# A change to a kernel

A Trainium2 kernel in Tile. Each change is traced through the code before it is run; then its result is given, and at the end why.

## The inputs

From the reference program:

~~~python
D_MODEL = 1024
BATCH = 1
SEQ = 256
DEPTH = 1
HEAD_DIM = 64
N_HEADS_FOX = 8
N_HEADS_DIL = 8
D_FOX = N_HEADS_FOX * HEAD_DIM
D_DIL = N_HEADS_DIL * HEAD_DIM
D_MIX = D_FOX + D_DIL
D_PROJ = 3 * D_FOX + 3 * D_DIL + N_HEADS_FOX
DIL_PATTERNS = ((128, 1), (512, 4), (2048, 16))
BLOCK = 128
ROPE_THETA = 10000.0
N_GROUPS = 4
EXPERTS_PER_GROUP = 8
N_EXPERTS = N_GROUPS * EXPERTS_PER_GROUP
TOP_K_INNER = 2
D_EXPERT = 512
EPS = 1e-6
NEG = -1e30
FORGET_BIAS_INIT = 3.0
DEPTH_2 = 2
GRID_W = 64
CTX_LEN = 256
N_DIFF_HEADS = 6
DIFF_HEAD_DIM = 64
DIFF_V_DIM = 2 * DIFF_HEAD_DIM
N_FOURIER_GROUPS = 4
FOURIER_GROUP_DIM = 64
ATTN_QK_W = N_DIFF_HEADS * 2 * DIFF_HEAD_DIM
ATTN_V_W = N_DIFF_HEADS * DIFF_V_DIM
FOURIER_W = N_FOURIER_GROUPS * FOURIER_GROUP_DIM
EVEN_IN_W = 2 * ATTN_QK_W + ATTN_V_W + FOURIER_W
EVEN_MIX_W = ATTN_V_W + FOURIER_W
CONV_K = 3
N_EXPERTS_2 = 16
EC_CAPACITY_FACTOR = 2
D_EXPERT_2 = 1024
ROPE_BASE = 10000.0
Q_BLOCK = 128
N_ODD = DEPTH_2 // 2
def setup_inputs(seed=0):
    out = dict(first_inputs(seed))
    for name, value in second_inputs(seed + 1).items():
        if name != "x":
            out[name + "_2"] = value
    return out
def setup_inputs(seed=0):
    import zlib
    import numpy as np
    out = dict(_drawn_inputs(seed))
    spreads = {}
    factors = {'q_norm_fox': 4.823,
     'k_norm_fox': 3.163,
     'q_norm_dil': 2.936,
     'k_norm_dil': 3.381,
     'out_norm_fox': 2.724,
     'out_norm_dil': 3.616,
     'b_router_group': 8.0,
     'b_router_expert': 4.656,
     'norm_mix_2': 5.848,
     'norm_ffn_2': 6.842,
     'attn_q_norm_2': 8.0,
     'attn_k_norm_2': 8.0,
     'lam_q1_2': 3.204,
     'lam_k1_2': 3.01,
     'lam_q2_2': 4.155,
     'lam_k2_2': 3.607,
     'attn_subln_2': 8.0}
    for name, (base, spread) in spreads.items():
        noise = np.random.default_rng([zlib.crc32(name.encode()), seed]).standard_normal(out[name].shape)
        drawn = base * np.exp(spread * noise) if base else spread * noise
        out[name] = __import__('jax').numpy.asarray(drawn.astype(out[name].dtype))
    for name, factor in factors.items():
        out[name] = (out[name] * factor).astype(out[name].dtype)
    return out
~~~

## The kernel

This version passes the check below. Parts that the changes do not touch are left out, as marked.

~~~python
import math
from contextlib import ExitStack
import numpy as np
import concourse.bass as bass
import concourse.tile as tile
from concourse import mybir
from concourse._compat import with_exitstack
F32 = mybir.dt.float32
I32 = mybir.dt.int32
F32R = mybir.dt.float32r
BF16 = mybir.dt.bfloat16
AF = mybir.ActivationFunctionType
# ... lines 13 to 18 left out
RING = 6
RING2 = 2
CTX = (13, 15, 17, 18, 21, 22, 25, 26)
class Pack:
    def __init__(self):
        self.at, self.parts, self.n = {}, [], 0
    def add(self, name, a):
        a = np.asarray(a).reshape(128, -1)
        self.at[name] = (self.n, self.n + a.shape[1])
        self.parts.append(a)
        self.n += a.shape[1]
# ... lines 30 to 109 left out
BIG = ["x", "w_in", "w_out", "w_gate", "w_up", "w_down", "ctx_2", "ada_w_2", "attn_w_in_2", "attn_w_out_2",
       "conv_w_in_2", "conv_w_out_2", "moe_w_gate_2", "moe_w_up_2", "moe_w_down_2"]
def flow(units):
    live = []
    for u in units:
        next(u, None)
        live = [g for g in live if not next(g, True)]
        live.append(u)
    while live:
        live = [g for g in live if not next(g, True)]
def chain(units):
    last = iter(())
    for product, finish in units:
        next(product, None)
        for _ in last:
            pass
        for _ in product:
# ... lines 127 to 129 left out
    for _ in last:
        pass
class Stream:
# ... lines 133 to 135 left out
    def add(self, key, *srcs):
        self.plan.append((key, srcs))
# ... lines 138 to 140 left out
    def pump(self, upto=None):
        while self.at < (upto or len(self.plan)):
# ... lines 143 to 152 left out
            for src in srcs:
                n = math.prod(src.shape[1:])
                v = t[:, a:a + n]
                if len(srcs) > 1 and src.shape[1] == 8:
                    v = t.rearrange("p (a b) -> p a b", a=8)[:, :, a // 8:(a + n) // 8]
                elif len(src.shape) == 4:
                    v = v.rearrange("p (a b c) -> p a b c", a=src.shape[1], b=src.shape[2])
                else:
                    v = v.rearrange("p (a b) -> p a b", a=src.shape[1])
# ... lines 162 to 164 left out
    def take(self, key, a=8):
        return self.tiles[key].rearrange("p (a b) -> p a b", a=a)
    def done(self, *keys):
# ... lines 168 to 171 left out
class Net:
    def __init__(self, ctx, tc, I, packs, out, dbg=None):
        self.packs = packs
        self.ctx, self.tc, self.nc, self.I, self.out = ctx, tc, tc.nc, I, out
# ... lines 176 to 207 left out
    def rstd(self, ms, shape, more=None):
        nc, sm = self.nc, self.sm
        r = sm.tile(shape, F32, tag="rs_r", name="rs_r")
# ... lines 211 to 214 left out
        nc.gpsimd.tensor_tensor(r, r, self.mhalf.to_broadcast(shape), op=ALU.pow)
        return r
    def norm_T(self, src, xh, dst, G, SH, ps, tag, bufs, chunks=(0, 1)):
# ... lines 218 to 250 left out
    def staged(self, src, wk):
        t = [wk.tile([128, 512], F32R, tag=f"w{n}", name=f"w{n}", bufs=3) for n in "hl"]
        v = t
        if len(src.shape) == 3:
            v = [x.rearrange("p (a b) -> p a b", a=src.shape[1]) for x in t]
# ... lines 256 to 261 left out
    def product(self, w, lhs, nk, outs, wk, every):
        for k in range(nk):
            p = self.staged(w(k), wk)
            self.three(outs, [lhs(k, c) for c in range(2)], [p, p], k == 0, k == nk - 1)
            if (k + 1) % every == 0 and k + 1 < nk:
                yield
# ... lines 268 to 311 left out
    def plan(self):
        I, add = self.I, self.st.add
        def ada(l, v):
            src = I["ada_w_2"][l].rearrange("(p k) f -> p k f", k=8)
            for hf in range(2):
                f0 = v * 1024 + hf * 512
                add(("ada", l, v, hf), src[:, :, f0:f0 + 512])
        def out(name, w):
            w = w.rearrange("(k p) d -> p k d", p=128)
            for i in range(2):
                add((name, i), w[:, 4 * i:4 * i + 4, :])
        win = I["w_in"][0].rearrange("(p k) f -> p k f", k=8)
        def in1(col):
            w = win[:, :, col:col + 512]
            add(("in1", col), *((w[:, 0:4], w[:, 4:8]) if col == 512 else (w,)))
        for col in (512, 0, 1024):
            in1(col)
        ada(0, 0)
        in1(2048)
        ada(0, 1)
        in1(1536)
        in1(2560)
        out("out1", I["w_out"][0])
        ada(0, 2)
        ada(0, 3)
        win2 = I["attn_w_in_2"][0].rearrange("(p k) f -> p k f", k=8)
        for e in range(32):
            add(("g", 0, e), I["w_gate"][0, e].rearrange("(p k) f -> p k f", k=8))
            add(("u", 0, e), I["w_up"][0, e].rearrange("(p k) f -> p k f", k=8))
            add(("d", 0, e), I["w_down"][0, e].rearrange("(n p c) d -> p n c d", n=2, c=2))
            i = CTX.index(e) // 2 - 1 if e in CTX and CTX.index(e) % 2 == 0 else -1
            if i >= 0:
                add(("ctx", i), win2[:, :, 768 + 512 * i:1280 + 512 * i])
        ada(0, 4)
# ... lines 346 to 354 stand in the diff
        win3 = I["conv_w_in_2"][0].rearrange("(p k) f -> p k f", k=8)
        for q in range(2):
            for n in (1, 2, 0):
                f0 = n * 1024 + q * 512
                add(("in3", n, q), win3[:, :, f0:f0 + 512])
            ada(1, 3 + q)
        out("out3", I["conv_w_out_2"][0])
        ada(1, 5)
        self.plan_moe2(1)
    def plan_moe2(self, l):
        I = self.I
        for e in range(16):
            for n, name in (("g", "moe_w_gate_2"), ("u", "moe_w_up_2")):
                w = I[name][l, e].rearrange("(p k) f -> p k f", k=8)
# ... lines 369 to 376 stand in the diff
        self.sm = ctx.enter_context(tc.tile_pool(name="sm", bufs=3))
        self.st = Stream(nc, ctx.enter_context(tc.tile_pool(name="ring", bufs=RING)), RING)
        self.plan()
        x = self.x = cp.tile([128, 2, 1024], F32, name="x")
        self.new_xh()
        kp = cp.tile([128, self.packs["p"].n], F32, name="kp")
        nc.sync.dma_start(x[:, 0], I["x"][0, 0:128])
        nc.sync.dma_start(kp[:, 0:136], I["k_p"][:, 0:136])
        nc.sync.dma_start(x[:, 1], I["x"][0, 128:256])
        P = self.P = self.packed("p", kp)
        self.kp = kp
        self.ident, self.tris, self.ones = P("ident"), P("tris"), P("ones")
        self.mod = {}
        self.cnt16 = cp.tile([128, 2, 128], BF16, name="cnt16")
        self.mhalf = cp.tile([128, 1], F32, name="mhalf")
        nc.gpsimd.memset(self.mhalf, -0.5)
        self.iota32 = cp.tile([128, 32], F32, name="iota32")
        nc.gpsimd.iota(self.iota32, pattern=[[1, 32]], base=-1000, channel_multiplier=0,
                       allow_small_or_imprecise_dtypes=True)
        self.iota4 = cp.tile([128, 4, 32], F32, name="iota4")
        nc.gpsimd.iota(self.iota4, pattern=[[0, 4], [1, 32]], base=-1000, channel_multiplier=0,
# ... lines 398 to 414 left out
    def ada(self, *a):
        for _ in self.ada_unit(*a):
            pass
    def ada_unit(self, l, v, wk, ps, tag, ptag, on_pe, bufs=2, wait=0, pbufs=2, row=None):
# ... lines 419 to 423 left out
        for hf in range(2):
            w = self.st.take(("ada", l, v, hf))
            r = row[:, hf * 512:hf * 512 + 512]
# ... lines 427 to 437 left out
            self.st.done(("ada", l, v, hf))
        for _ in range(1 + wait):
            yield
# ... lines 441 to 467 left out
    def gate_rows(self, l, v, g, ps, tag, bufs=2):
# ... lines 469 to 478 left out
    def add_gated(self, b, gate, c, hf):
        nc = self.nc
        xs = self.x[:, c, hf * 512:hf * 512 + 512]
        nc.vector.tensor_tensor(b, b, gate[:, hf * 512:hf * 512 + 512], op=ALU.mult)
        nc.vector.tensor_tensor(xs, b, xs, op=ALU.add)
    def mixer1(self):
        nc, tc, I = self.nc, self.tc, self.I
        with ExitStack() as cx:
# ... lines 487 to 492 left out
            st = self.st
            st.pump(1)
            nc.sync.dma_start(ka, I["k_a"])
            st.pump(2)
            nc.sync.dma_start(self.kp[:, 136:], I["k_p"][:, 136:])
            nc.sync.dma_start(kb, I["k_b"])
            st.pump()
# ... lines 500 to 510 left out
            self.norm_T(lambda c: self.x[:, c, :], lambda c: self.xh[:, c], tuple(hT), self.P("g_mix"), None, ps, "pj", 4)
# ... lines 512 to 536 left out
            def banks():
                return [ps.tile([128, 512], F32, tag="pj", name="pj_ps", bufs=4) for _ in range(2)]
            def product(col, b, every):
                w = st.take(("in1", col))
                yield from self.product(lambda k: w[:, k, :], self.columns(hT), 8, b, wk, every)
                st.done(("in1", col))
            def fox_post(col, b):
# ... lines 544 to 553 left out
                yield
                dst = fqT if q else fkT
                for c in range(2):
                    for hq in range(2):
                        t = ps.tile([128, 4, 128], F32, tag="tp", name="ext_ps")
# ... lines 559 to 565 left out
            def dil_post(col, b, wait=0):
# ... lines 567 to 571 left out
                for _ in range(1 + wait):
                    yield
                for c in range(2):
                    t = ps.tile([128, 4, 128], F32, tag="tp", name="dil_ps")
# ... lines 576 to 584 left out
            def value_post(col, b):
                for c in range(2):
                    self.evac((vf if col == 1024 else vd)[:, c, :], b[c])
                yield
            def unit(col, post, every, *a):
                b = banks()
                yield from product(col, b, every)
                yield from post(col, b, *a)
            def pair(col, post, every=8):
                b = banks()
                return product(col, b, every), post(col, b)
# ... lines 596 to 598 left out
            def head(h, wait=1):
                j, dil = h // 2, h >= 8
                qT, kT = (dqT[:, h - 8, :], dkT[:, j - 4, :]) if dil else (fqT[:, h, :], fkT[:, h, :])
                v, mask = (vd, lncnt) if dil else (vf, causal)
                v = v[:, :, h % 8 * 64:h % 8 * 64 + 64]
                sc = ps.tile([128, 512], F32, tag="pj", name="sc_ps", bufs=4)[:, 0:384]
                nc.tensor.matmul(sc[:, 0:256], qT[:, 128:256], kT, start=True, stop=True)
                nc.tensor.matmul(sc[:, 256:384], qT[:, 0:128], kT[:, 0:128], start=True, stop=True)
                s = wk.tile([128, 384], F32, tag="s", name="s", bufs=3)
                nm = sm.tile([128, 2], F32, tag="nm", name="nm")
                l = sm.tile([128, 2], F32, tag="l", name="l")
                for i, (a, b) in enumerate(((0, 256), (256, 384))):
                    nc.vector.tensor_tensor_reduce(out=s[:, a:b], in0=sc[:, a:b], in1=mask[:, a:b], scale=-1.0,
                                                   scalar=3e38, op0=ALU.add, op1=ALU.min, accum_out=nm[:, i:i + 1])
                    nc.scalar.activation(s[:, a:b], s[:, a:b], AF.Exp, bias=nm[:, i:i + 1], scale=-1.0,
                                         accum_out=l[:, i:i + 1])
                nc.vector.reciprocal(l, l)
                for i, (a, b) in enumerate(((0, 256), (256, 384))):
                    nc.vector.tensor_scalar(s[:, a:b], s[:, a:b], l[:, i:i + 1], None, op0=ALU.mult)
                for _ in range(wait):
                    yield
                t = ps.tile([128, 384], F32, tag="tp", name="pT_ps")
                for i, a in enumerate((256, 0, 128)):
                    nc.tensor.transpose(t[:, i * 128:i * 128 + 128], s[:, a:a + 128], self.ident)
                pT = wk.tile([128, 384], F32, tag="pT", name="pT", bufs=1)
                self.evac(pT, t)
                yield
                o = av[h % 2 * 64:h % 2 * 64 + 64, :]
                nc.tensor.matmul(o, v[:, 0, :], pT[:, 0:256], start=True, stop=False)
                nc.tensor.matmul(o[:, 128:256], v[:, 1, :], pT[:, 256:384], start=False, stop=True)
                if h % 2:
                    hi, lo = (t[:, j % 4, :] for t in oT[j // 4])
                    nc.scalar.activation(hi, av, AF.Copy, scale=gout[:, j:j + 1])
                    nc.vector.scalar_tensor_tensor(lo, av, gout[:, j:j + 1], hi.bitcast(F32), op0=ALU.mult,
                                                   op1=ALU.subtract)
# ... lines 634 to 649 stand in the diff
                    rs[g] = self.rstd(ss, [128, 2])
                for c in range(2):
                    xs = self.x[:, c, hf * 512:hf * 512 + 512]
                    nc.vector.scalar_tensor_tensor(xs, b[c], rs[g][:, c:c + 1], xs, op0=ALU.mult, op1=ALU.add)
                if hf:
                    st.done(("out1", g))
            none = lambda: iter(())
            chain([pair(512, fox_post), pair(0, fox_post, 4), pair(1024, value_post, 4)])
            self.conditions()
            rt = self.rope_tables(c1, wk, cos, sin, (K("gdq"), K("gdk")), 1, "rt")
            lam_init = 0.8 - 0.6 * math.exp(-0.3 * 0)
            a0 = self.packs["a"].at["lam_q1_2"][0]
            lp = wk.tile([128, 2, 64], F32, tag="s", name="lp", bufs=3)
            nc.gpsimd.tensor_tensor(lp.rearrange("p a d -> p (a d)"), ka[:, a0:a0 + 128], ka[:, a0 + 128:a0 + 256],
                                    op=ALU.mult)
            le = sm.tile([128, 2], F32, name="le")
            nc.vector.tensor_reduce(out=le, in_=lp, axis=AX.X, op=ALU.add)
            nc.scalar.activation(le, le, AF.Exp)
            self.nlam = self.cp.tile([128, 1], F32, name="nlam")
            nc.vector.tensor_tensor(self.nlam, le[:, 1:2], le[:, 0:1], op=ALU.subtract)
            nc.vector.tensor_scalar(self.nlam, self.nlam, -lam_init, None, op0=ALU.add)
            self.subln = self.cp.tile([128, 1], F32, name="subln")
            nc.vector.tensor_scalar(self.subln, self.P("subln"), 1.0 - lam_init, None, op0=ALU.mult)
            oT[0] = [c1.tile([128, 4, 256], F32R, tag="ext", name="oTf", bufs=2) for _ in range(2)]
            dkT = c1.tile([128, 4, 256], F32, tag="dk", name="dkT")
            flow([ada(0), unit(2048, dil_post, 2, 2), head(0), head(1), head(2), ada(1), head(3), head(4), head(5), head(6),
                  head(7)])
            dqT = c1.tile([128, 8, 256], F32, tag="fq", name="dqT")
            nc.gpsimd.memset(dqT, 0.0)
            o1 = c1.tile([128, 8, 256], F32R, tag="fk", name="oTd")
# ... lines 680 to 686 stand in the diff
        self.dump("x1", self.x)
    def router(self, ps, hT, cols):
        nc = self.nc
        n = sum(w(0).shape[1] for w in cols)
        b = ps.tile([128, 2, n], F32, tag="a", name="rt_ps", bufs=3)
        for c in range(2):
            a = 0
            for w in cols:
                m = w(0).shape[1]
                for k in range(8):
                    nc.tensor.matmul(b[:, c, a:a + m], hT(k)[:, c * 128:c * 128 + 128], w(k),
                                     start=k == 0, stop=k == 7)
                a += m
        return b
    def half_T(self, wk):
        t = [wk.tile([128, 4, 256], F32, tag="xgT", name="hTh") for _ in range(2)]
        return lambda k: t[k // 4][:, k % 4, :]
    def experts(self, ne, F, posm, comb, G, SH, tiles, wk, ps, y, hook=None, gate=None):
        nc = self.nc
        Fh = F // 2
        nch = Fh // 128
        xgT = None
        for e in range(ne):
# ... lines 710 to 724 left out
            wg, wu, wd, done = tiles(e)
            sl = (e % 4) * 32
            gu = ps.tile([128, Fh], F32, tag="a", name="gu_ps", bufs=3)
            for k in range(8):
                for j in range(4):
                    w = (wu if j < 2 else wg)(k)
# ... lines 731 to 733 left out
            done("g")
            h = wk.tile([64, nch, 128], F32, tag="h", name="h")
            hs = wk.tile([64, Fh], F32, tag="hs", name="hs")
            nc.scalar.activation(hs, gu[64:128, :], AF.Silu)
            nc.vector.tensor_tensor(h, gu[0:64, :].rearrange("p (m c) -> p c m", c=nch),
                                    hs.rearrange("p (m c) -> p c m", c=nch), op=ALU.mult)
            wt = ps.tile([128, 512], F32, tag="t", name="t_ps", bufs=1)
            for c in range(2):
                wdup = wk.tile([128, 128], F32, tag="wdup", name="wdup", bufs=4)
                nc.vector.tensor_scalar(wdup, self.iota4.rearrange("p j s -> p (j s)"), posm[:, c, e:e + 1],
                                        comb[:, c, e:e + 1], op0=ALU.is_equal, op1=ALU.mult)
                nc.tensor.transpose(wt[:, c * 128:c * 128 + 128], wdup, self.ident)
            WT = wk.tile([128, 256], F32, tag="WT", name="WT")
            self.evac(WT, wt[:, 0:256])
            ht = ps.tile([128, 512], F32, tag="t", name="t_ps", bufs=1)
            for c in range(nch):
                nc.tensor.transpose(ht[:, c * 64:c * 64 + 64], h[:, c, :], self.ident[0:64, 0:64])
            hT = wk.tile([128, nch, 64], F32, tag="eh", name="eh")
            self.evac(hT.rearrange("p c s -> p (c s)"), ht[:, 0:nch * 64])
            q = 2 * nch // 4
            for hf in range(2):
                d = ps.tile([128, 512], F32, tag="a", name="d_ps", bufs=3)
                for i in range(q):
# ... lines 757 to 763 stand in the diff
                if gate is None:
                    self.evac(ysb, d)
                else:
                    nc.vector.tensor_tensor(ysb, d, gate[:, hf * 512:hf * 512 + 512], op=ALU.mult)
                for c in range(2):
                    nc.tensor.matmul(y[c][hf], WT[:, c * 128:c * 128 + 128], ysb, start=e == 0, stop=e == ne - 1)
            if hook:
                hook(e)
    def first_hot(self, z, mx, n, name):
        nc, sm = self.nc, self.sm
        v = sm.tile([128, 2, n], F32, tag=name + "v", name=name + "v", bufs=1)
        nc.vector.tensor_tensor(v, z, mx[:, :, None].to_broadcast([128, 2, n]), op=ALU.is_ge)
        nc.vector.tensor_tensor(v, v, self.rank[:, None, 0:n].to_broadcast([128, 2, n]), op=ALU.mult)
        mv = sm.tile([128, 2], F32, tag=name + "m", name=name + "m", bufs=1)
        nc.vector.tensor_reduce(out=mv, in_=v, axis=AX.X, op=ALU.max)
        oh = sm.tile([128, 2, n], F32, tag=name + "o", name=name + "o", bufs=1)
        nc.vector.tensor_tensor(oh, v, mv[:, :, None].to_broadcast([128, 2, n]), op=ALU.is_equal)
        return oh
    def prefix(self, ps, m, n):
        nc = self.nc
        b = ps.tile([128, 3, n], F32, tag="a", name="pre_ps", bufs=3)
        tris, ones = self.cnt16[:, 0], self.cnt16[:, 1]
        nc.tensor.matmul(b[:, 0, :], tris, m[:, 0, :], start=True, stop=True)
        nc.tensor.matmul(b[:, 1, :], ones, m[:, 0, :], start=True, stop=False)
        nc.tensor.matmul(b[:, 1, :], tris, m[:, 1, :], start=False, stop=True)
        nc.tensor.matmul(b[:, 2, :], ones, m[:, 0, :], start=True, stop=False)
# ... lines 790 to 797 stand in the diff
        nc, tc, I, sm = self.nc, self.tc, self.I, self.sm
        with ExitStack() as cx:
            wk = cx.enter_context(tc.tile_pool(name="m1_wk", bufs=2, reuse_waits="tile"))
            ps = cx.enter_context(tc.tile_pool(name="m1_ps", bufs=1, space=PSUM))
            hT = self.half_T(wk)
            self.norm_T(lambda c: self.x[:, c, :], lambda c: self.xh[:, c], hT, self.P("g_ffn"), None, ps, "a", 3)
            z = self.router(ps, hT, [self.wcols("wr1")])
            ze = sm.tile([128, 2, 32], F32, name="ze", bufs=1)
            zg = sm.tile([128, 2, 4], F32, name="zg", bufs=1)
            nc.vector.tensor_tensor(zg, z[:, :, 32:36], self.P("brg")[:, None, :].to_broadcast([128, 2, 4]), op=ALU.add)
            nc.vector.tensor_tensor(ze, z[:, :, 0:32], self.P("bre")[:, None, :].to_broadcast([128, 2, 32]), op=ALU.add)
            mg = sm.tile([128, 2], F32, name="mg")
            nc.vector.tensor_reduce(out=mg, in_=zg, axis=AX.X, op=ALU.max)
            ohg = self.first_hot(zg, mg, 4, "g")
            nc.vector.tensor_tensor(zg, zg, mg[:, :, None].to_broadcast([128, 2, 4]), op=ALU.subtract)
            nc.scalar.activation(zg, zg, AF.Exp)
            pg = sm.tile([128, 2], F32, name="pg")
            nc.vector.tensor_reduce(out=pg, in_=zg, axis=AX.X, op=ALU.add)
            nc.vector.tensor_scalar(ohg, ohg, -1.0, 1e30, op0=ALU.add, op1=ALU.mult)
            z4 = ze.rearrange("p c (g e) -> p c g e", g=4)
            nc.vector.tensor_tensor(z4, z4, ohg[:, :, :, None].to_broadcast([128, 2, 4, 8]), op=ALU.add)
# ... lines 819 to 830 left out
            g1 = sm.tile([128, 2], F32, name="g1")
            nc.vector.scalar_tensor_tensor(g1, m2, 1.0, pg, op0=ALU.add, op1=ALU.mult)
            nc.vector.reciprocal(g1, g1)
            nc.vector.tensor_tensor(m2, m2, g1, op=ALU.mult)
            comb = sm.tile([128, 2, 32], F32, name="comb", bufs=1)
            posm = sm.tile([128, 2, 32], F32, name="posm", bufs=1)
            nc.vector.scalar_tensor_tensor(posm, mask, -1000.0, pos[:, 0:2, :], op0=ALU.mult, op1=ALU.add)
            nc.vector.tensor_tensor(comb, oh1, g1[:, :, None].to_broadcast([128, 2, 32]), op=ALU.mult)
            nc.vector.tensor_tensor(oh2, oh2, m2[:, :, None].to_broadcast([128, 2, 32]), op=ALU.mult)
            nc.vector.tensor_tensor(comb, comb, oh2, op=ALU.add)
            self.dump("comb1", comb)
            self.over = sm.tile([128, 2, 32], F32, name="over", bufs=1)
            nc.vector.tensor_scalar(self.over, pos[:, 0:2, :], 31.5, None, op0=ALU.is_ge)
            nc.vector.tensor_tensor(self.over, self.over, comb, op=ALU.mult)
            most = sm.tile([128, 1], F32, name="most", bufs=1)
            nc.vector.tensor_reduce(out=most, in_=pos[:, 2, :], axis=AX.X, op=ALU.max)
            self.most = sm.tile([128, 1], I32, name="most_i", bufs=1)
            nc.vector.tensor_copy(self.most, most)
            y = [[ps.tile([128, 512], F32, name=f"y{c}{h}") for h in range(2)] for c in range(2)]
            def tiles(e):
                wg, wu = (self.st.take((n, 0, e)) for n in "gu")
# ... lines 852 to 858 stand in the diff
                    steps.pop(0)()
            self.experts(32, 512, posm, comb, self.P("g_ffn"), None, tiles, wk, ps, y, hook)
            self.add_out(y)
    def moe1_overflow(self):
        nc, tc, I, sm = self.nc, self.tc, self.I, self.sm
        n = nc.values_load(self.most[0:1, 0:1], min_val=0, max_val=256)
        with ExitStack() as cx:
            wk = cx.enter_context(tc.tile_pool(name="ov_wk", bufs=1, reuse_waits="tile"))
            ps = cx.enter_context(tc.tile_pool(name="ov_ps", bufs=1, space=PSUM))
            with tc.If(n > 32):
                hT = wk.tile([128, 8, 256], F32, name="ov_hT8")
                for k in range(8):
                    t = ps.tile([128, 2, 128], F32, name="ov_xT")
                    for c in range(2):
                        nc.tensor.transpose(t[:, c, :], self.xh[:, c, k, :], self.ident)
                    nc.vector.tensor_scalar(hT[:, k, :], t.rearrange("p c t -> p (c t)"), self.P("g_ffn")[:, k:k + 1], None,
                                            op0=ALU.mult)
                ctr = wk.tile([128, 1], F32, name="ctr")
                nc.vector.memset(ctr, -1000.0)
                with tc.For_i(0, 32, 1) as e:
                    ds = bass.ds(e, 1)
                    wd = wk.tile([128, 4, 1024], F32, name="ov_d")
                    nc.sync.dma_start(wd, I["w_down"][0, ds].rearrange("o (p k) f -> p (o k) f", k=4))
# ... lines 882 to 888 left out
                    for c in range(2):
# ... lines 890 to 897 left out
                        hs = wk.tile([128, 512], F32, name="ov_hs")
                        nc.scalar.activation(hs, g, AF.Silu)
                        h = wk.tile([128, 4, 128], F32, name="ov_h")
                        nc.vector.tensor_tensor(h, u.rearrange("p (m c) -> p c m", c=4),
                                                hs.rearrange("p (m c) -> p c m", c=4), op=ALU.mult)
# ... lines 903 to 907 left out
                        for hf in range(2):
                            d = ps.tile([128, 512], F32, name="ov_dp")
                            for k in range(4):
                                nc.tensor.matmul(d, eT[:, k, :], wd[:, k, hf * 512:hf * 512 + 512],
                                                 start=k == 0, stop=k == 3)
                            xs = self.x[:, c, hf * 512:hf * 512 + 512]
                            nc.vector.scalar_tensor_tensor(xs, d, w[:, c:c + 1], xs, op0=ALU.mult, op1=ALU.add)
        self.dump("x2", self.x)
    def context_steps(self, ce, wk, ps):
        nc, tc, I, sm = self.nc, self.tc, self.I, self.sm
# ... lines 918 to 932 left out
        def project(i, c):
            b = ps.tile([128, 512], F32, tag="a", name="cx_ps", bufs=3)
            w = self.st.take(("ctx", i))
            for k in range(8):
                nc.tensor.matmul(b, hcT[:, k, c * 128:c * 128 + 128], w[:, k, :], start=k == 0, stop=k == 7)
            if c:
                self.st.done(("ctx", i))
# ... lines 940 to 953 left out
    def mixer2(self):
        nc, tc, I, sm = self.nc, self.tc, self.I, self.sm
        with ExitStack() as cx:
# ... lines 957 to 959 left out
            st = self.st
# ... lines 961 to 964 left out
            self.ada(0, 4, wk, ps, "pj", "tp", True, 4)
# ... lines 966 to 970 left out
            self.norm_T(lambda c: self.x[:, c, :], lambda c: self.xh[:, c], tuple(hT), self.mod["G", 0, 1, 0],
                        self.mod["SH", 0, 0, 0], ps, "pj", 4)
            kT, v = self.kT2, self.v2
            def banks(n=2):
                return [ps.tile([128, 512], F32, tag="pj", name="pj2_ps", bufs=4) for _ in range(n)]
            def product(col, b):
                w = st.take(("in2", col))
                yield from self.product(lambda k: w[:, k, :], self.columns(hT), 8, b, wk, 8)
                st.done(("in2", col))
            def post(b, n, which, h0, also):
# ... lines 981 to 987 left out
                yield
                for c in range(2 if n else 0):
                    t = ps.tile([128, 4, 128], F32, tag="tp", name="qk_ps")
# ... lines 991 to 1005 left out
            def head(h, c, wait=1):
                l = sm.tile([128, 2], F32, tag="l2", name="l2")
                p = []
                for m in range(2):
                    s = ps.tile([128, 512], F32, tag="pj", name="sc2_ps", bufs=4)
                    nc.tensor.matmul(s, qT[:, 2 * h + m, c * 128:c * 128 + 128], kT[:, h, :], start=True, stop=True)
                    nm = sm.tile([128, 1], F32, tag="nm2", name="nm2")
                    nc.vector.tensor_reduce(out=nm, in_=s, axis=AX.X, op=ALU.max, negate=True)
                    pm = room[0][:, 2 * m + c, :]
                    nc.scalar.activation(pm, s, AF.Exp, bias=nm, accum_out=l[:, m:m + 1])
                    p.append(pm)
                nc.vector.reciprocal(l, l)
                nc.vector.tensor_tensor(l[:, 1:2], l[:, 1:2], nlam, op=ALU.mult)
                nc.scalar.activation(p[1], p[1], AF.Copy, scale=l[:, 1:2])
                nc.vector.scalar_tensor_tensor(p[0], p[0], l[:, 0:1], p[1], op0=ALU.mult, op1=ALU.add)
                for _ in range(wait):
                    yield
                t = ps.tile([128, 4, 128], F32, tag="tp", name="aT_ps")
                for i in range(4):
                    nc.tensor.transpose(t[:, i, :], p[0][:, i * 128:i * 128 + 128], self.ident)
                ta = room[1][:, c, :].rearrange("p (i q) -> p i q", i=4)
                self.evac(ta, t, True)
                yield
                o = ps.tile([128, 128], F32, tag="av", name="av2_ps")
                for i in range(4):
                    nc.tensor.matmul(o, ta[:, i, :], v[:, i, h * 128:h * 128 + 128], start=i == 0, stop=i == 3)
                sq = wk.tile([128, 128], F32, tag="sq2", name="sq2", bufs=1)
                nc.scalar.activation(sq, o, AF.Square, scale=128 ** -0.5, accum_out=oss[:, c, h:h + 1])
                r = self.rstd(oss[:, c, h:h + 1], [128, 1])
                a = wk.tile([128, 128], F32, tag="att", name="att")
                nc.vector.tensor_scalar(a, o, r, None, op0=ALU.mult)
                yield
                t = ps.tile([128, 128], F32, tag="tp", name="attT_ps")
                nc.tensor.transpose(t, a, self.ident)
                hi, lo = part(h, c)
                nc.scalar.activation(hi, t, AF.Copy, scale=subln)
                nc.vector.scalar_tensor_tensor(lo, t, subln, hi.bitcast(F32), op0=ALU.mult, op1=ALU.subtract)
            def fourier():
# ... lines 1044 to 1046 left out
                ft = [wk.tile([128, 2, 256], F32, tag="xn", name="ft", bufs=2) for _ in range(2)]
                for s in range(2):
                    b = ps.tile([128, 2, 2, 128], F32, tag="pj", name="ft_ps", bufs=4)
# ... lines 1050 to 1054 left out
                yield
                b = ps.tile([128, 2, 256], F32, tag="pj", name="fo_ps", bufs=4)
                for j in range(2):
                    nc.tensor.matmul(b[:, j, :], cd, ft[0][:, j, :], start=True, stop=False)
                    nc.tensor.matmul(b[:, j, :], sd, ft[1][:, j, :], start=False, stop=True)
                for c in range(2):
                    for j in range(2):
                        hi, lo = part(6 + j, c)
                        self.split(hi, lo, b[:, j, c * 128:c * 128 + 128])
            room, lows = [], {}
            high = self.cp.tile([128, 2, 8, 128], F32R, tag="xh", name="high")
            part = lambda k, c: (high[:, c, k, :], lows[k // 4][c][:, k % 4, :])
            def f_at(c):
                if not room:
                    room.extend(c1.tile([128, 4, 512], F32, tag=f"hT{n}", name=f"room{n}") for n in "hl")
                return room[1][:, 2, c * 256:c * 256 + 256]
            tabs = wk.tile([128, 1024], F32, tag="ada_row", name="tabs", bufs=1)[:, 0:512]
            nc.gpsimd.dma_start(tabs, I["k_c"])
            chain([pair(768, 8, 1, 0), pair(0, 8, 0, 0), pair(1280, 4, 1, 4, lambda c: v[:, c, 0:256]),
                   pair(1792, 0, 0, 0, lambda c: v[:, c, 256:768]), pair(512, 4, 0, 4, f_at)])
            for _ in fourier():
# ... lines 1076 to 1082 stand in the diff
                for _ in self.product(lambda k: w[(k + 6) % 8 // 4][:, (k + 6) % 4, hf * 512:hf * 512 + 512],
                                      lambda k, c: part((k + 6) % 8, c), 8, b, wk, 8):
                    pass
# ... lines 1086 to 1092 stand in the diff
        nc, tc, I, sm = self.nc, self.tc, self.I, self.sm
        with ExitStack() as cx:
            wk = cx.enter_context(tc.tile_pool(name="e_wk", bufs=2, reuse_waits="tile"))
            c1 = cx.enter_context(tc.tile_pool(name="e_c", bufs=1, reuse_waits="tile"))
            ps = cx.enter_context(tc.tile_pool(name="e_ps", bufs=2, space=PSUM))
            hT = [c1.tile([128, 8, 256], F32R, name=f"hT{n}") for n in "hl"]
            self.norm_T(lambda c: self.x[:, c, :], lambda c: self.xh[:, c], tuple(hT), self.mod["G", 1, 1, 0],
                        self.mod["SH", 1, 0, 0], ps, "pj", 5)
            row, gate = (self.xh[:, i].rearrange("p k m -> p (k m)") for i in range(2))
            st = self.st
            cw = self.P("conv_w", pattern="p (t j) -> p t j", t=3)
            zT = [c1.tile([128, 8, 256], F32R, name=f"zT{n}") for n in "hl"]
            self.gate_rows(1, 2, gate, ps, "tp")
            for q in range(2):
                w = {n: st.take(("in3", n, q)) for n in (1, 2, 0)}
                for jj in range(4):
                    j = 4 * q + jj
                    b = {}
                    for n in (1, 2, 0):
                        b[n] = ps.tile([128, 256], F32, tag="pj", name="cv_ps", bufs=5)
                        for kh in range(2):
# ... lines 1114 to 1128 left out
                st.done(*[("in3", n, q) for n in (1, 2, 0)])
                for _ in self.ada_unit(1, 3 + q, wk, ps, "pj", "tp", True, 5, 0, 2, row):
                    pass
            w = [st.take(("out3", i), 4) for i in range(2)]
            for hf in range(2):
                b = [ps.tile([128, 512], F32, tag="pj", name="o3_ps", bufs=5) for _ in range(2)]
                for _ in self.product(lambda k: w[k // 4][:, k % 4, hf * 512:hf * 512 + 512], self.columns(zT), 8, b, wk, 8):
                    pass
                for c in range(2):
                    self.add_gated(b[c], gate, c, hf)
            st.done(("out3", 0), ("out3", 1))
            for _ in self.ada_unit(1, 5, wk, ps, "pj", "tp", True, 5, 0, 2, row):
                pass
        self.dump("x5", self.x)
    def moe2(self, l):
        nc, tc, I, sm = self.nc, self.tc, self.I, self.sm
        with ExitStack() as cx:
# ... lines 1146 to 1178 left out
            tb = tau[:, None, :].to_broadcast([128, 2, 16])
            nc.vector.tensor_tensor(ge[:, :, 0:16], aff, tb, op=ALU.is_gt)
            nc.vector.tensor_tensor(ge[:, :, 16:32], aff, tb, op=ALU.is_equal)
            pre = self.prefix(ps, ge, 32)
            need = sm.tile([128, 16], F32, name="need", bufs=1)
            nc.vector.tensor_scalar(need, pre[:, 2, 0:16], -1.0, 32.0, op0=ALU.mult, op1=ALU.add)
            nb = need[:, None, :].to_broadcast([128, 2, 16])
            sel = sm.tile([128, 2, 16], F32, name="sel", bufs=1)
            nc.vector.tensor_tensor(sel, pre[:, 0:2, 16:32], nb, op=ALU.is_lt)
            nc.vector.tensor_tensor(sel, sel, ge[:, :, 16:32], op=ALU.mult)
            nc.vector.tensor_tensor(sel, sel, ge[:, :, 0:16], op=ALU.add)
            posm = sm.tile([128, 2, 16], F32, name="posm2", bufs=1)
            nc.vector.tensor_tensor(posm, pre[:, 0:2, 16:32], nb, op=ALU.min)
            nc.vector.tensor_tensor(posm, posm, pre[:, 0:2, 0:16], op=ALU.add)
            nc.vector.scalar_tensor_tensor(posm, sel, -1000.0, posm, op0=ALU.mult, op1=ALU.add)
            y = [[ps.tile([128, 512], F32, name=f"z{c}{h}") for h in range(2)] for c in range(2)]
            def tiles(e):
                def halves(name):
                    t = [self.st.take((name, 1 + l, e, i), 4) for i in range(2)]
                    return lambda k: t[k // 4][:, k % 4, :]
# ... lines 1199 to 1205 stand in the diff
        self.dump(f"x{4 + 2 * l}", self.x)
    def build(self):
        nc, tc = self.nc, self.tc
        self.setup()
        self.mixer1()
        with tc.tile_pool(name="ce", bufs=1, reuse_waits="tile") as ce:
            self.kT2 = ce.tile([128, 6, 512], F32, name="kT2")
            self.v2 = ce.tile([128, 4, 768], F32, name="v2")
            self.moe1(ce)
            self.moe1_overflow()
            self.mixer2()
        self.st.widen(self.ctx.enter_context(tc.tile_pool(name="ring2", bufs=RING2, reuse_waits="tile")), RING2)
        self.new_xh()
# ... lines 1219 to 1225 stand in the diff
        Net(ctx, tc, I, packs, out, dbg).build()
def arrays_of(inputs):
    packs = small_inputs(inputs)
    arrays = {n: np.ascontiguousarray(inputs[n]) for n in BIG}
    arrays.update({f"k_{key}": pack.array() for key, pack in packs.items()})
    return arrays, packs
def kernel(**inputs):
    import concourse.bacc as bacc
    from concourse.bass_utils import run_bass_kernel_spmd
    nc = bacc.Bacc("TRN2", target_bir_lowering=False, num_devices=1)
    arrays, packs = arrays_of(inputs)
    I = {n: nc.dram_tensor(f"in_{n}", a.shape, mybir.dt.from_np(a.dtype), kind="ExternalInput").ap()
         for n, a in arrays.items()}
    out = nc.dram_tensor("out", (1, 256, 1024), F32, kind="ExternalOutput").ap()
    with tile.TileContext(nc) as tc:
        kernel_body(tc, I, packs, out)
    r = run_bass_kernel_spmd(nc, [{f"in_{n}": a for n, a in arrays.items()}], core_ids=[0])
    return r.results[0]["out"]
~~~

## The check

Each version is built for the chip and then run in the instruction-level simulator with its race detector on. The run must end, and the outputs must be finite and agree with the reference within bounds. A version can fail by a data race, a semaphore race, a deadlock, NaN or inf, wrong values, a read of memory that it has not written, or a refusal by the build. The simulator fills memory that was never written with NaN and refuses most reads of bytes that still belong to an earlier tile. Tile gives a tile its slot at its first write; tiles of one tag take their slots in the order in which the code first writes them, while other ready work may be reordered; a deadlock over slots is found when the kernel is built. The race detector takes semaphore waits and drains, with what follows from them, as order. Queue order serves between TensorE's matmuls and transposes, except in the row-tile case below; on another engine it does not order a compute instruction's write after an earlier compute instruction's read, whatever the distance. It also counts as data races, when nothing orders them, two engines on one PSUM bank and 32-partition quadrant, reads included; two matmuls from different row tiles of one tiling mode into one bank and quadrant; and two Pool instructions in which different Q7 cores both read or both write the same 16 partitions, the cores being counted from each operand's start partition. A wait on an engine's compute instruction covers its earlier compute instructions. Most reads of SBUF or PSUM bytes last written under another tensor's name are refused, padding included.

## Change 1, to the kernel above

~~~diff
--- before.py
+++ after.py
@@ -346,9 +346,9 @@
         for c0 in (768, 0, 1280, 1792):
             add(("in2", c0), win2[:, :, c0:c0 + 512])
         add(("in2", 512), win2[:, :, 512:768], win2[:, :, 2304:2560])
-        out("out2", I["attn_w_out_2"][0])
         ada(0, 5)
         ada(1, 0)
+        out("out2", I["attn_w_out_2"][0])
         ada(1, 1)
         ada(1, 2)
         self.plan_moe2(0)
@@ -369,8 +369,10 @@
                 for i in range(2):
                     self.st.add((n, 1 + l, e, i), w[:, 4 * i:4 * i + 4, :])
             w = I["moe_w_down_2"][l, e].rearrange("(n p c) d -> n p c d", n=2, c=4)
+            if (l, e) == (1, 15):
+                w = I["moe_w_down_2"][l, e].rearrange("(n p c) (h d) -> h p n c d", n=2, c=4, h=2)
             for i in range(2):
-                self.st.add(("d", 1 + l, e, i), w[i])
+                self.st.add(("d", 1 + l, e, i), *((w[i][:, 0], w[i][:, 1]) if len(w[i].shape) == 4 else (w[i],)))
     def setup(self):
         nc, tc, I, ctx = self.nc, self.tc, self.I, self.ctx
         cp = self.cp = ctx.enter_context(tc.tile_pool(name="cp", bufs=1))
@@ -634,16 +636,19 @@
                     sq = wk.tile([128, 256], F32, tag="osq", name="osq", bufs=1)
                     nc.scalar.activation(sq, av, AF.Square, scale=512 ** -0.5)
                     yield
+                    yield
                     for c in range(2):
                         nc.tensor.matmul(oss[:, c, j // 4, j % 4:j % 4 + 1], sq[:, c * 128:c * 128 + 128],
                                          self.ones[:, 0:1], start=True, stop=True)
             def ada(v):
                 return self.ada_unit(0, v, wk, ps, "pj", "tp", True, 4)
             rs = {}
-            def out(g, hf, every):
+            def out(g, hf, every, late=0):
                 w = st.take(("out1", g), 4)
                 b = banks()
                 yield from self.product(lambda k: w[:, k, hf * 512:hf * 512 + 512], self.columns(oT[g]), 4, b, wk, every)
+                for _ in range(late):
+                    yield
                 if g not in rs:
                     ss = sm.tile([128, 2], F32, name="oss")
                     nc.vector.tensor_reduce(out=ss, in_=oss[:, :, g, :], axis=AX.X, op=ALU.add)
@@ -680,7 +685,7 @@
             oT[1] = [o1[:, 0:4], o1[:, 4:8]]
             chain([pair(1536, dil_post), pair(2560, value_post)])
             flow([head(8, 2), out(0, 0, 1), head(9, 2), head(10, 2), ada(2), head(11, 2), out(0, 1, 1), head(12, 2),
-                  head(13, 2), head(14, 2), head(15, 2), out(1, 0, 1)])
+                  head(13, 2), head(14, 2), head(15, 2), out(1, 0, 1, 1)])
             for _ in out(1, 1, 4):
                 pass
             self.ada(0, 3, wk, ps, "pj", "tp", True, 4)
@@ -757,7 +762,7 @@
                     for j in range(4):
                         n, c = (j * q + i) // nch, (j * q + i) % nch
                         nc.tensor.matmul(d[32 * j:32 * j + 32, :], hT[:, c, n * 32:n * 32 + 32],
-                                         wd(n, c)[:, hf * 512:hf * 512 + 512], start=i == 0, stop=i == q - 1)
+                                         wd(n, c, hf), start=i == 0, stop=i == q - 1)
                 if hf:
                     done("d")
                 ysb = wk.tile([128, 512], F32, tag="ysb", name="ysb", bufs=3)
@@ -790,8 +795,8 @@
         nc.tensor.matmul(b[:, 2, :], ones, m[:, 1, :], start=False, stop=True)
         return b
     def add_out(self, y):
-        for c in range(2):
-            for h in range(2):
+        for h in range(2):
+            for c in range(2):
                 xs = self.x[:, c, h * 512:h * 512 + 512]
                 self.nc.vector.tensor_tensor(xs, y[c][h], xs, op=ALU.add)
     def moe1(self, ce):
@@ -852,7 +857,7 @@
                 wd = self.st.take(("d", 0, e), 4)
                 def done(n):
                     self.st.done(*((("g", 0, e), ("u", 0, e)) if n == "g" else (("d", 0, e),)))
-                return (lambda k: wg[:, k, :]), (lambda k: wu[:, k, :]), (lambda n, c: wd[:, 2 * n + c, :]), done
+                return (lambda k: wg[:, k, :]), (lambda k: wu[:, k, :]), (lambda n, c, hf: wd[:, 2 * n + c, hf * 512:hf * 512 + 512]), done
             steps = self.context_steps(ce, wk, ps)
             def hook(e):
                 if e in CTX:
@@ -1076,7 +1081,10 @@
                 lows[1] = [wk.tile([128, 4, 128], F32R, tag="ro", name="low1", bufs=2) for _ in range(2)]
             lows[0] = [wk.tile([128, 4, 128], F32R, tag="xn", name="low0", bufs=2) for _ in range(2)]
             gate = self.gate_rows(0, 2, room[1][:, 2:4, :].rearrange("p a b -> p (a b)"), ps, "tp")
-            flow([head(h, c) for h in range(6) for c in range(2)])
+            units = [head(h, c) for h in range(6) for c in range(2)]
+            for i, (l, v_) in ((4, (0, 5)), (9, (1, 0))):
+                units.insert(i, self.ada_unit(l, v_, wk, ps, "pj", "tp", True, 4))
+            flow(units)
             w = [st.take(("out2", i), 4) for i in range(2)]
             for hf in range(2):
                 b = banks()
@@ -1086,7 +1094,7 @@
                 for c in range(2):
                     self.add_gated(b[c], gate, c, hf)
             st.done(("out2", 0), ("out2", 1))
-            for l, v_ in ((0, 5), (1, 0), (1, 1), (1, 2)):
+            for l, v_ in ((1, 1), (1, 2)):
                 self.ada(l, v_, wk, ps, "pj", "tp", True, 4)
         self.dump("x3", self.x)
     def mixer3(self):
@@ -1199,7 +1207,10 @@
                 def done(n):
                     self.st.done(*[(m, 1 + l, e, i) for m in ("gu" if n == "g" else "d") for i in range(2)])
                 wd = [self.st.take(("d", 1 + l, e, i), 4) for i in range(2)]
-                return halves("g"), halves("u"), (lambda n, c: wd[n][:, c, :]), done
+                if (l, e) == (1, 15):
+                    wh = [self.st.take(("d", 1 + l, e, i), 8) for i in range(2)]
+                    return halves("g"), halves("u"), (lambda n, c, hf: wh[hf][:, 4 * n + c, :]), done
+                return halves("g"), halves("u"), (lambda n, c, hf: wd[n][:, c, hf * 512:hf * 512 + 512]), done
             gate = self.gate_rows(l, 5, wk.tile([128, 1024], F32, name="gate", bufs=1), ps, "a", 3)
             self.experts(16, 1024, posm, aff, G, SH, tiles, wk, ps, y, None, gate)
             self.add_out(y)
@@ -1219,7 +1230,9 @@
         self.moe2(0)
         self.mixer3()
         self.moe2(1)
-        nc.sync.dma_start(self.out[0].rearrange("(c p) d -> p c d", p=128), self.x)
+        for h in range(2):
+            hs = slice(512 * h, 512 * h + 512)
+            nc.sync.dma_start(self.out[0].rearrange("(c p) d -> p c d", p=128)[:, :, hs], self.x[:, :, hs])
 @with_exitstack
 def kernel_body(ctx, tc, I, packs, out, dbg=None):
     with tc.manual_schedule(engines={SP}):
~~~

### Trace

1. The hunks, in order.
 - Plan: `out("out2", ...)` moves behind `ada(0, 5)` and `ada(1, 0)`. Ring stream order.
 - `plan_moe2`: for `(1, 15)` the down weight becomes two tiles split by output half, each from two sources.
 - mixer1 `head`: one more `yield` before the `oss` matmuls. Touches `osq` (bufs=1) and the PSUM tile `oss`.
 - `out` gains `late`; `out(1, 0, 1, 1)` uses it.
 - `experts`: `wd(n, c, hf)`, with its three providers.
 - `add_out`: loop order swapped.
 - mixer2: ada (0,5) and (1,0) enter the head flow; only (1,1) and (1,2) remain behind `out2`.
 - The output goes out in two DMAs.

2. Does the stream order still match the takes? The new plan after `in2` is ada(0,5)×2, ada(1,0)×2, out2×2, ada(1,1)×2, ada(1,2)×2. In mixer2 the chain takes the five `in2` tiles, the flow takes ada(0,5) then ada(1,0), then comes `w = [st.take(("out2", i), 4) ...]`, then the last two adas. The sequences agree. At most two ring tiles are held together here, against RING = 6, so no load waits for a tile whose release lies behind a later take. Had `out2` stayed first, it would have occupied two slots, but it moved with the code.

3. Can `osq` (bufs=1) be rewritten before its reader is traced? In `flow`, unit i runs segment k at step i+k, the new unit before the live ones and the live ones in age order.
 - First flow, wait=1: `sq` is written in segment 2 and the `oss` matmuls are in segment 4. h1 (index 3) writes at 5 and reads at 7; h3 (index 6) 8 and 10; h5 (index 8) 10 and 12; h7 (index 10) 12 and 14. At step 10, h3 is older than h5, so its read is traced before the next write; step 12 is alike.
 - Second flow, wait=2: `sq` in segment 3, `oss` in segment 5. h9 (index 2) 5 and 7; h11 (index 5) 8 and 10; h13 (index 8) 11 and 13; h15 (index 10) 13 and 15. At step 13, h13 reads before h15 writes.
 No new tile waits on a read traced later.

4. Does `out(1, 0, 1, 1)` reduce `oss` before h15's column exists? It is index 11. The product with nk=4 and every=1 yields three times, so k=0..3 run at steps 11..14. `late=1` moves the reduction to step 15. h15's matmuls are also at step 15, and h15 stands earlier in `live`. The write is traced first and Tile makes the read wait. Without `late` the read would have been at 14, one step early; the added argument closes exactly that.
 The product's operands: k=3 at step 14 needs j=7, written by h15 at step 13.
 `out(0, 0, 1)` reduces group 0 at step 4, all of whose columns were written in the first flow. Its two `pj` banks are untouched; `out(1, 0)` keeps its banks one step longer, when no new unit starts.

5. The split down weight. `w` has shape [2, 128, 2, 4, 512] as (h, p, n, c, d); `w[i]` is [128, 2, 4, 512], length 4, so two sources [128, 4, 512] are added. Other experts give [128, 4, 1024], length 3, a single source. In `pump`, `n` = 2048 and `src.shape[1] == 8` is false, the source has three dims, so the `else` branch views `t[:, a:a+2048]` as (4, 512). The advance of `a` lies in left-out lines, but `in1` column 512 already sends two [128, 4, 512] sources through this branch.
 The tile therefore holds n=0 in rows 0..3 and n=1 in rows 4..7 of `take(..., 8)`. The read `wh[hf][:, 4 * n + c, :]` with hf=1, n=1, c=3 gives row 7 of the second half, columns 512..1023 of the weight. Both dimensions agree, every byte is written, and the operand is 512 wide. The unused `wd` view in that branch reads nothing.

6. The ordinary providers. moe1: `wd[:, 2 * n + c, hf * 512:hf * 512 + 512]`; moe2: `wd[n][:, c, hf * 512:...]`. Both are the former slice moved into the lambda. `done("d")` still follows the hf=1 matmuls and releases keys i=0 and 1, so the first half is not freed early.

7. The ada units among mixer2's heads. Indices: heads at 0..3, ada at 4, heads 5..8, ada at 9, then the rest. `room[0]` and `room[1]` are plain shared tiles, so trace order alone keeps their contents right. Head at i writes `pm` at i, transposes it at i+1, writes `ta` at i+1 and reads it at i+2. The next head with the same c starts at i+2 or i+3 and writes `ta` at i+3 or later. Insertion only widens the gaps.
 The gate sits in `room[1][:, 2:4]`, while `ta` uses rows 0 and 1.

8. Does `ada_row` (one buffer) block? `tabs` took that tag earlier; its readers in `fourier()` are traced before the flow. The first ada begins at step 4 and yields once after its product, then its remaining work follows, before the second begins at step 9, as far as the printed yields show. The rest of the body, including any other `wk` tag it takes, is left out. The tags passed, `"pj"`, `"tp"` and bufs 4, are those of `self.ada(0, 4, ...)` in the same pools, and mixer1 runs such units inside a head flow. The live `lows` tiles hold `xn` and `ro`; whether the left-out lines use those cannot be seen, and mixer1 gives no sign of it.

9. Names: `l`, `i` and `v_` in the new loop do not overwrite `v`, and `head` has its own `l` and `i`. Arguments of `ada_unit` are bound at the call.

10. Results: `add_out` performs the same four adds on disjoint slices. Each output DMA reads `self.x[:, :, hs]` and writes the matching [128, 2, 512] DRAM view; together they cover all 1024 columns. The Trainium skill says a completion semaphore orders a DMA behind its producers; Tile makes the DMA wait for the VectorE adds.

11. Weighing: no traced place leads to a failure. The riskiest new access is the `oss` reduction in `out(1, 0, 1, 1)`, closed by `for _ in range(late)` together with age order in `flow`. The residual doubt is the unseen body of `ada_unit` in mixer2. The forecast is that it passes.

Verdict before the run: it passes the check (chance of passing: 87 in 100).

### Result

The version passed the check.

## Why change 1 passed

A near version read memory that it had not written, or went out of bounds:

~~~text
RuntimeError: Attempt to read data for psum tensor av_ps_245 (id: 7) accessed memory that's partially uninitialized
~~~

From that version to this one:

~~~diff
--- before.py
+++ after.py
@@ -644,8 +644,10 @@
                 return self.ada_unit(0, v, wk, ps, "pj", "tp", True, 4)
             rs = {}
-            def out(g, hf, every):
+            def out(g, hf, every, late=0):
                 w = st.take(("out1", g), 4)
                 b = banks()
                 yield from self.product(lambda k: w[:, k, hf * 512:hf * 512 + 512], self.columns(oT[g]), 4, b, wk, every)
+                for _ in range(late):
+                    yield
                 if g not in rs:
                     ss = sm.tile([128, 2], F32, name="oss")
@@ -684,5 +686,5 @@
             chain([pair(1536, dil_post), pair(2560, value_post)])
             flow([head(8, 2), out(0, 0, 1), head(9, 2), head(10, 2), ada(2), head(11, 2), out(0, 1, 1), head(12, 2),
-                  head(13, 2), head(14, 2), head(15, 2), out(1, 0, 1)])
+                  head(13, 2), head(14, 2), head(15, 2), out(1, 0, 1, 1)])
             for _ in out(1, 1, 4):
                 pass
~~~

The place most easily broken is the group-1 reduction of `oss` in mixer1. With the added `yield`, a head with wait=2 writes `osq` in segment 3 and issues its `oss` matmuls in segment 5. `head(15, 2)` is index 10 of the second `flow`, so its column is traced at step 15. `out(1, 0, ...)` is index 11; with `every=1` its four products occupy steps 11 to 14.

`for _ in range(late): yield`, fed by `out(1, 0, 1, 1)`, moves `tensor_reduce` to step 15. There `flow` advances the older head first, so the matmuls are traced before the read and Tile orders them.

The near version lacks exactly these lines: its reduction is traced at step 14. The other three columns of group 1 come at steps 7, 10 and 13, but the fourth is unwritten, which fits "partially uninitialized". That `oss` lies in the tensor the message calls `av_ps_245` is likely; its allocation is left out. The rule, from the message and the check, is that memory may not be read by an instruction such as this `tensor_reduce` before it is written. Tile's dependencies follow trace order, so it cannot hold a read for a write traced later.

The trace in hindsight. The forecast was right, and step 4 decided it; its steps 14 and 15 recount correctly, as do the `osq` pairs of step 3 and the window of step 7. Step 10 miscites: "a completion semaphore orders a DMA behind its producers". The DMA page gives that advice for a DMA that reads what an earlier DMA wrote; here the VectorE-to-DMA wait comes from Tile's semaphores. Step 5's advance of `a` and step 8's `ada_unit` tags and `ada_row` readers rested on left-out lines. The pass settles those doubts for the simulator only; the chip was not run.

To carry over. When a yield is added to a generator run by a step-by-step scheduler like `flow`, recount the step of every write against each read in other units, above all the last producer against a reduction over all its columns.
